# Decay-weight layout of the mLSTM head loop: 640-column tiles split into 512-column tiles plus a shared diagonal tile, with the code that consumes them and the pool of a small statistics tile

A Trainium2 kernel in Tile, reviewed for correctness before it was run.

## The reference

~~~python
import jax, jax.numpy as jnp
from jax import lax
import numpy as np
D_MODEL = 1024
BATCH = 1
SEQ = 512
DEPTH = 1
F_WIDTH = D_MODEL
F_GROUPS = 4
F_GROUP_DIM = F_WIDTH // F_GROUPS
M_WIDTH = 2 * D_MODEL
M_HEADS = 4
M_HEAD_DIM = M_WIDTH // M_HEADS
QKV_BLOCK = 4
CONV_K = 5
CHUNK = 128
N_BRANCHES = 2
EPS = 1e-6
IN_COLS = 2 * F_WIDTH + 3 * M_WIDTH + N_BRANCHES * D_MODEL
kernel_name = "hybrid_fnet_mlstm_gated_block"
def rmsnorm(x, w):
    xf = x.astype(jnp.float32)
    y = xf * lax.rsqrt(jnp.mean(xf * xf, axis=-1, keepdims=True) + EPS)
    return (y * w.astype(jnp.float32)).astype(x.dtype)
def fourier_mix(xf):
    b, s, _ = xf.shape
    xg = xf.astype(jnp.float32).reshape(b, s, F_GROUPS, F_GROUP_DIM)
    y = jnp.fft.fft2(xg, axes=(1, 3), norm="ortho").real
    return y.reshape(b, s, F_WIDTH).astype(xf.dtype)
def block_diag_proj(x, w):
    b, s, width = x.shape
    xb = x.reshape(b, s, width // QKV_BLOCK, QKV_BLOCK)
    return jnp.einsum('bsnc,ncd->bsnd', xb, w).reshape(b, s, width)
def centred_dwconv(x, w, bias):
    y = lax.conv_general_dilated(
        x, w[:, None, :], window_strides=(1,),
        padding=[(CONV_K // 2, CONV_K // 2)],
        dimension_numbers=('NWC', 'WIO', 'NWC'),
        feature_group_count=x.shape[-1])
    return y + bias
def mlstm_chunkwise(q, k, v, i_pre, log_f):
    b, h, s, d = q.shape
    nc = s // CHUNK
    def to_chunks(t):
        t = t.reshape(b, h, nc, CHUNK, *t.shape[3:])
        return jnp.moveaxis(t, 2, 0)
    xs = (to_chunks(q), to_chunks(k), to_chunks(v), to_chunks(i_pre), to_chunks(log_f))
    lower = jnp.tril(jnp.ones((CHUNK, CHUNK), dtype=bool))
    def step(carry, inp):
        c_st, n_st, m_st = carry
        qt, kt, vt, it, ft = inp
        bcum = jnp.cumsum(ft, axis=-1)
        dmat = bcum[..., :, None] - bcum[..., None, :] + it[..., None, :]
        dmat = jnp.where(lower, dmat, -jnp.inf)
        m_t = jnp.maximum(bcum + m_st[..., None], jnp.max(dmat, axis=-1))
        s_mat = jnp.einsum('bhtd,bhsd->bhts', qt, kt) * jnp.exp(dmat - m_t[..., None])
        inter = jnp.exp(bcum + m_st[..., None] - m_t)
        num = (jnp.einsum('bhts,bhsd->bhtd', s_mat, vt)
               + inter[..., None] * jnp.einsum('bhvk,bhtk->bhtv', c_st, qt))
        den = jnp.sum(s_mat, axis=-1) + inter * jnp.einsum('bhk,bhtk->bht', n_st, qt)
        h_out = num / jnp.maximum(jnp.abs(den), jnp.exp(-m_t))[..., None]
        g = bcum[..., -1]
        w_log = g[..., None] - bcum + it
        m_new = jnp.maximum(g + m_st, jnp.max(w_log, axis=-1))
        decay = jnp.exp(g + m_st - m_new)
        ws = jnp.exp(w_log - m_new[..., None])
        c_new = decay[..., None, None] * c_st + jnp.einsum('bhs,bhsv,bhsk->bhvk', ws, vt, kt)
        n_new = decay[..., None] * n_st + jnp.einsum('bhs,bhsk->bhk', ws, kt)
        return (c_new, n_new, m_new), h_out
    init = (jnp.zeros((b, h, d, d), jnp.float32),
            jnp.zeros((b, h, d), jnp.float32),
            jnp.zeros((b, h), jnp.float32))
    _, hs = lax.scan(step, init, xs)
    return jnp.moveaxis(hs, 0, 2).reshape(b, h, s, d)
def setup_inputs(seed: int = 0) -> dict:
    key = jax.random.key(seed)
    ks = jax.random.split(key, 24)
    def nrm(k, shape, scale):
        return jax.random.normal(k, shape, jnp.float32) * scale
    gate_in = 3 * M_WIDTH
    f_bias = jnp.broadcast_to(jnp.linspace(3.0, 6.0, M_HEADS, dtype=jnp.float32), (DEPTH, M_HEADS))
    nb = M_WIDTH // QKV_BLOCK
    return {
        "x": nrm(ks[0], (BATCH, SEQ, D_MODEL), 1.0),
        "norm_w": 1.0 + nrm(ks[1], (DEPTH, D_MODEL), 0.02),
        "w_in": nrm(ks[2], (DEPTH, D_MODEL, IN_COLS), D_MODEL ** -0.5),
        "w_fourier": nrm(ks[3], (DEPTH, F_WIDTH, D_MODEL), F_WIDTH ** -0.5),
        "conv_w": nrm(ks[4], (DEPTH, CONV_K, M_WIDTH), CONV_K ** -0.5),
        "conv_b": nrm(ks[5], (DEPTH, M_WIDTH), 0.02),
        "w_q": nrm(ks[6], (DEPTH, nb, QKV_BLOCK, QKV_BLOCK), QKV_BLOCK ** -0.5),
        "w_k": nrm(ks[7], (DEPTH, nb, QKV_BLOCK, QKV_BLOCK), QKV_BLOCK ** -0.5),
        "w_v": nrm(ks[8], (DEPTH, nb, QKV_BLOCK, QKV_BLOCK), QKV_BLOCK ** -0.5),
        "w_igate_fwd": nrm(ks[9], (DEPTH, gate_in, M_HEADS), 0.1 * gate_in ** -0.5),
        "b_igate_fwd": nrm(ks[10], (DEPTH, M_HEADS), 0.1),
        "w_fgate_fwd": nrm(ks[11], (DEPTH, gate_in, M_HEADS), 0.1 * gate_in ** -0.5),
        "b_fgate_fwd": f_bias + nrm(ks[12], (DEPTH, M_HEADS), 0.01),
        "w_igate_bwd": nrm(ks[13], (DEPTH, gate_in, M_HEADS), 0.1 * gate_in ** -0.5),
        "b_igate_bwd": nrm(ks[14], (DEPTH, M_HEADS), 0.1),
        "w_fgate_bwd": nrm(ks[15], (DEPTH, gate_in, M_HEADS), 0.1 * gate_in ** -0.5),
        "b_fgate_bwd": f_bias + nrm(ks[16], (DEPTH, M_HEADS), 0.01),
        "hnorm_w": 1.0 + nrm(ks[17], (DEPTH, M_WIDTH), 0.02),
        "skip_w": 1.0 + nrm(ks[18], (DEPTH, M_WIDTH), 0.02),
        "w_mlstm": nrm(ks[19], (DEPTH, M_WIDTH, D_MODEL), M_WIDTH ** -0.5),
        "w_out": nrm(ks[20], (DEPTH, D_MODEL, D_MODEL), D_MODEL ** -0.5),
        "final_norm_w": 1.0 + nrm(ks[21], (D_MODEL,), 0.02),
    }
def reference(x, norm_w, w_in, w_fourier, conv_w, conv_b, w_q, w_k, w_v,
              w_igate_fwd, b_igate_fwd, w_fgate_fwd, b_fgate_fwd,
              w_igate_bwd, b_igate_bwd, w_fgate_bwd, b_fgate_bwd,
              hnorm_w, skip_w, w_mlstm, w_out, final_norm_w):
    bsz, seq, _ = x.shape
    split_points = np.cumsum([F_WIDTH, F_WIDTH, M_WIDTH, M_WIDTH, M_WIDTH]).tolist()
    def to_heads(t):
        return jnp.transpose(t.reshape(bsz, seq, M_HEADS, M_HEAD_DIM), (0, 2, 1, 3)).astype(jnp.float32)
    for l in range(DEPTH):
        h = rmsnorm(x, norm_w[l])
        proj = h @ w_in[l]
        x_f, z_f, x_m, z_m, o_m, g_logits = jnp.split(proj, split_points, axis=-1)
        y_a = (fourier_mix(x_f) * jax.nn.silu(z_f)) @ w_fourier[l]
        x_c = jax.nn.silu(centred_dwconv(x_m, conv_w[l], conv_b[l]))
        q = block_diag_proj(x_c, w_q[l])
        k = block_diag_proj(x_c, w_k[l])
        v = block_diag_proj(x_m, w_v[l])
        qkv = jnp.concatenate([q, k, v], axis=-1)
        i_fwd = jnp.transpose(qkv @ w_igate_fwd[l] + b_igate_fwd[l], (0, 2, 1)).astype(jnp.float32)
        f_fwd = jax.nn.log_sigmoid(jnp.transpose(qkv @ w_fgate_fwd[l] + b_fgate_fwd[l], (0, 2, 1)).astype(jnp.float32))
        i_bwd = jnp.transpose(qkv @ w_igate_bwd[l] + b_igate_bwd[l], (0, 2, 1)).astype(jnp.float32)
        f_bwd = jax.nn.log_sigmoid(jnp.transpose(qkv @ w_fgate_bwd[l] + b_fgate_bwd[l], (0, 2, 1)).astype(jnp.float32))
        qh = to_heads(q) * (M_HEAD_DIM ** -0.5)
        kh = to_heads(k)
        vh = to_heads(v)
        h_fwd = mlstm_chunkwise(qh, kh, vh, i_fwd, f_fwd)
        h_bwd = jnp.flip(mlstm_chunkwise(jnp.flip(qh, 2), jnp.flip(kh, 2), jnp.flip(vh, 2),
                                         jnp.flip(i_bwd, 2), jnp.flip(f_bwd, 2)), 2)
        h_cell = jnp.transpose(h_fwd + h_bwd, (0, 2, 1, 3))
        h_cell = h_cell * jax.nn.sigmoid(o_m.astype(jnp.float32)).reshape(bsz, seq, M_HEADS, M_HEAD_DIM)
        h_cell = h_cell * lax.rsqrt(jnp.mean(h_cell * h_cell, axis=-1, keepdims=True) + EPS)
        h_cell = h_cell.reshape(bsz, seq, M_WIDTH).astype(x.dtype) * hnorm_w[l]
        y_b = ((h_cell + skip_w[l] * x_c) * jax.nn.silu(z_m)) @ w_mlstm[l]
        g_a, g_b = jnp.split(jax.nn.sigmoid(g_logits), N_BRANCHES, axis=-1)
        x = x + (g_a * y_a + g_b * y_b) @ w_out[l]
    return rmsnorm(x, final_norm_w)
_drawn_inputs = setup_inputs
def setup_inputs(seed=0):
    import zlib
    import numpy as np
    out = dict(_drawn_inputs(seed))
    spreads = {}
    factors = {'norm_w': 3.095,
     'conv_b': 3.349,
     'w_igate_fwd': 3.915,
     'b_igate_fwd': 64.0,
     'w_fgate_fwd': 8.0,
     'w_igate_bwd': 3.878,
     'b_igate_bwd': 26.019,
     'w_fgate_bwd': 8.0,
     'hnorm_w': 53.285,
     'skip_w': 25.273,
     'final_norm_w': 7.58}
    for name, (base, spread) in spreads.items():
        noise = np.random.default_rng([zlib.crc32(name.encode()), seed]).standard_normal(out[name].shape)
        drawn = base * np.exp(spread * noise) if base else spread * noise
        out[name] = __import__('jax').numpy.asarray(drawn.astype(out[name].dtype))
    for name, factor in factors.items():
        out[name] = (out[name] * factor).astype(out[name].dtype)
    return out
~~~

## The kernel before

This version passed the check below.

Parts that the change does not touch are left out, as marked.

~~~python
import math
from contextlib import ExitStack
import concourse.bass as bass
import concourse.tile as tile
from concourse import mybir
from concourse._compat import with_exitstack
F32 = mybir.dt.float32
F32R = mybir.dt.float32r
AF = mybir.ActivationFunctionType
ALU = mybir.AluOpType
AX = mybir.AxisListType
S = 512
D = 1024
P = 128
NH = 4
EPS = 1e-6
NRAW = 3
NG = 16
NB = 5
JOBS = (10, 13, 16, 22, 26, 29, 34, 37, 42, 45, 51, 56, 60)
NWARM = 13
XO = (4, 5, 6, 7, 8, 9, 10, 11, 12, 13, 14, 15, 0, 1, 2, 3)
NU0 = 3
RB_AT = (3, 6)
CONV_AT, DRAIN_AT = 4, 12
Z_FIRST = 3
SUMS_AT = ((0, 3), (0, 5), (1, 1), (1, 3))
LOW = ("ones", "mhalf", "warm", "vecs", "raw", "whi", "wlo", "consts", "rb", "rc", "rr", "ss", "fss", "gb")
HIGH = ("sz0", "sz1", "so0", "so1", "t2k")
V_NW, V_CB, V_CW, V_HN, V_SK = 0, 8, 24, 104, 120
V_WQ, V_WV, V_WK, V_WKR, V_END = 136, 200, 264, 328, 584
C_ID, C_MASK, C_BSEL, C_SEL, C_END = 0, 128, 160, 168, 296
F_CC, F_ST, F_ROW, F_END = 0, 514, 1026, 1155
@with_exitstack
def hybrid_block(ctx: ExitStack, tc, xT, xn, first, units, blocks, vecs, gates, gbias, consts, dft, fnw, out):
    nc = tc.nc
    te, ve, se, gp = nc.tensor, nc.vector, nc.scalar, nc.gpsimd
    pools = {}
    def open_pool(key, side):
        guard = tc.tile_pool(name=f"pool_{key}", bufs=1, side=side, reuse_waits="tile")
        pools[key] = (guard, guard.__enter__())
    def close_pool(key):
        pools.pop(key)[0].__exit__(None, None, None)
    open_pool("low", "left")
    open_pool("work", "left")
    open_pool("edge", "right")
    pools["edge"][1].tile([P, 24], F32, tag="edge", name="edge", bufs=1)
    open_pool("high", "right")
    open_pool("wide", "right")
    ps = ctx.enter_context(tc.tile_pool(name="ps", bufs=4, space=bass.MemoryType.PSUM))
    dram = ctx.enter_context(tc.tile_pool(name="sums", bufs=1, space=bass.MemoryType.DRAM))
    count = [0]
    def tl(tag, shape, dtype=F32, bufs=1, pool=None, shift=0):
        count[0] += 1
        if pool is None:
            pool = "wide" if tag[:2] in ("sa", "sb") else "gw" if tag in ("gwh", "gwl") else "low" if tag in LOW else "high" if tag in HIGH else "work"
        n = math.prod(shape[1:])
        t = pools[pool][1].tile([shape[0], -(-(n + shift) // 64) * 64], dtype, tag=tag, name=f"{tag}_{count[0]}", bufs=bufs)
        t = t[:, shift : shift + n]
        if len(shape) == 2:
            return t
        names = "abcd"[: len(shape) - 1]
        return t.rearrange(f"p ({' '.join(names)}) -> p {' '.join(names)}", **dict(zip(names, shape[1:])))
    def bank(tag, cols=512, rows=P):
        count[0] += 1
        return ps.tile([rows, cols], F32, tag=tag, name=f"{tag}_{count[0]}", bufs=4)
    def t2k(dtype=F32, cols=S):
        return tl("t2k", [P, cols], dtype, bufs=3)
    def pin(ins, on=True):
        return tc.keep_in_program_order(ins) if on else ins
    def hi_of(dst, src, scale=1.0, pinned=False):
        pin(se.activation(dst, src, AF.Copy, scale=scale), pinned)
    def lo_of(dst, src, hi, pinned=False):
        pin(ve.tensor_tensor(out=dst, in0=src, in1=hi.bitcast(F32), op=ALU.subtract), pinned)
# ... lines 75 to 79 left out
    sums = {(b, k): dram.tile([P, 4 * S], F32, tag=f"sum{b}{k}", name=f"sum{b}{k}") for b in range(NB) for k in range(4)}
    def blk(n, name):
        cs = slice((n % 4) * S, (n % 4 + 1) * S)
        if name[0] == "s":
            return sums[n // 4, int(name[1]) - 1][:, cs]
        return blocks[n // 4, {"a11": 0, "a12": 1, "a21": 2, "a22": 3}[name]][:, cs]
    seq = []
    for n in range(NG):
        seq += [(n, "a11"), (n - 1, "s3"), (n, "s1"), (n, "a12"), (n, "s2"), (n - 1, "a22"), (n, "s4")]
    seq = [blk(n, name) for n, name in seq if n >= 0]
    plan = [[units[i]] for i in range(64)] + [seq[i : i + 2] for i in range(0, len(seq), 2)]
    first_pair, last_pair = 64, len(plan)
    plan += [[blk(NG - 1, "s3")], [units[64]], [blk(NG - 1, "a22")]] + [[units[i]] for i in range(65, 72)]
    for name in ("a11", "s1", "a12", "s2", "s4", "s3", "a22"):
        src = sums[4, int(name[1]) - 1] if name[0] == "s" else blocks[4, {"a11": 0, "a12": 1, "a22": 3}[name]]
        plan += [[src[:, 1024 * n : 1024 * n + 1024]] for n in range(2)]
    nplan = len(plan)
    raws, items = {}, []
    state = {"raw": 0, "split": 0, "job": 0, "at": 0}
    def fetch():
        i = state["raw"]
        if i < nplan:
            raws[i] = tl("raw", [P, 1024], bufs=NRAW)
            if len(plan[i]) == 1:
                w = plan[i][0].shape[1]
                pin(nc.sync.dma_start(raws[i][:, 0:w], plan[i][0]))
            else:
                for n, src in enumerate(plan[i]):
                    pin(nc.sync.dma_start(raws[i][:, n * S : (n + 1) * S], src))
            state["raw"] += 1
    def raw_unit(i):
        while state["raw"] <= i:
            fetch()
        return raws.pop(i)
    def prepare():
        i = state["split"]
        r = raw_unit(i)
        extra = i >= first_pair and i % 4 >= 2
        hi = tl("gwh" if extra else "whi", [P, 1024], F32R, bufs=2)
        lo = tl("gwl" if extra else "wlo", [P, 1024], F32R, bufs=2)
        w = 1024 if len(plan[i]) == 2 else plan[i][0].shape[1]
        hi_of(hi[:, 0:w], r[:, 0:w], pinned=i <= NU0 + 2)
# ... lines 122 to 136 left out
    def unit():
# ... lines 138 to 143 left out
        return items.pop(0)
    ones = tl("ones", [P, P])
    gp.memset(ones, 1.0)
    mhalf = tl("mhalf", [P, 1])
    gp.memset(mhalf, -0.5)
    xt = [tl(f"{('vhi', 'vlo')[k // 4]}{k % 4}", [P, S]) for k in range(8)]
    vc = tl("vecs", [P, V_WKR])
    starts = [tl("raw", [P, 1024], bufs=NRAW)]
    nc.scalar.dma_start(vc[:, 0:8], vecs[:, 0:8])
    nc.scalar.dma_start(starts[0][:, 0:256], first[0][:, 0:256])
    nc.scalar.dma_start(starts[0][:, 256:768], first[0][:, 256:768])
    nc.sync.dma_start(xt[0], xT[0])
    warm = tl("warm", [P, 1])
    pin(se.activation(warm, mhalf, AF.Silu))
    junk = bank("wk")
    for n in range(NWARM):
        te.matmul(junk[:, 0:P], ones, ones, start=True, stop=True)
    def col(o):
        return vc[:, o : o + 1]
# ... lines 163 to 166 left out
    def split_x(k):
        hi_of(hv(x_hi, k), xt[k], scale=col(V_NW + k), pinned=True)
        pin(ve.scalar_tensor_tensor(out=hv(x_lo, k), in0=xt[k], scalar=col(V_NW + k), in1=hv(x_hi, k).bitcast(F32),
                                    op0=ALU.mult, op1=ALU.subtract))
    firsts = []
    state["raw"] = state["split"] = NU0
# ... lines 173 to 294 left out
    def proj(hooks={}, pinned=False):
        wh, wl = unit()
        acc = bank("acc")
        for k in range(8):
            if k in hooks:
                hooks[k]()
            ks = slice(k * P, (k + 1) * P)
            mm3(acc, wh[:, ks], wl[:, ks], hv(x_hi, k), hv(x_lo, k), k == 0, k == 7, pinned or any(at <= k for at in hooks))
        return acc
    def evac(dst, acc, func=None, pinned=False):
        pin(ve.tensor_tensor(out=dst, in0=acc, in1=rb, op=ALU.mult), pinned)
        if func:
            se.activation(dst, dst, func)
# ... lines 308 to 343 left out
    for d in range(1, Z_FIRST):
        z_unit(d)
        if d == 1:
            gate_mm(pending[::-1])
    a_col = tl("a_col", [P, 4, 64])
    em_r = tl("em_r", [P, S], F32R)
    mx_r = tl("mx_r", [P, S], F32R)
    bsel = tl("bsel", [P, 8], F32R)
    def gate_chain():
        gb = tl("gb", [64, 2])
        pin(nc.sync.dma_start(gb, gbias))
        graw = t2k()
        se.activation(graw, gate_ps, AF.Copy)
# ... lines 357 to 360 left out
        for j, t in enumerate((ig, z)):
            sp = bank("acc", rows=64)
            te.matmul(sp, ident_c[:, C_SEL + 64 * j : C_SEL + 64 * j + 64], graw, start=True, stop=True)
            se.activation(t[0:32, :], sp[0:32, :], AF.Identity, bias=gb[0:32, j : j + 1])
            se.activation(t[32:64, ::-1], sp[32:64, :], AF.Identity, bias=gb[32:64, j : j + 1])
        se.activation(e, z, AF.Abs)
        se.activation(e, e, AF.Exp, scale=-1.0)
        ve.tensor_scalar(out=u, in0=e, scalar1=1.0, scalar2=None, op0=ALU.add)
        ve.scalar_tensor_tensor(out=w, in0=u, scalar=-1.0, in1=e, op0=ALU.add, op1=ALU.subtract)
# ... lines 370 to 372 left out
        fc = e
        ve.tensor_tensor_scan(out=fc, data0=ones[0:64, 0:1].to_broadcast([64, S]), data1=w, initial=0.0,
                              op0=ALU.mult, op1=ALU.add)
        a, mx = u, z
        ve.tensor_tensor(out=a, in0=ig, in1=fc, op=ALU.subtract)
# ... lines 378 to 388 left out
    def gate_cols(an):
        tp = bank("acc", cols=256)
        for b in range(4):
            te.transpose(tp[:, b * 64 : (b + 1) * 64], an[:, b * P : (b + 1) * P], ident[0:64, 0:64])
        ve.tensor_copy(a_col.rearrange("p b r -> p (b r)"), tp)
    half = tl("half", [P, 2, 2])
    gp.memset(half, 0.0)
    for dr in range(2):
        gp.memset(half[:, dr, dr : dr + 1], 1.0)
    half_r = tl("half_r", [P, 2, P], F32R)
    pin(se.activation(half_r.rearrange("p r (j m) -> p r j m", j=2), half.unsqueeze(3).to_broadcast([P, 2, 2, 64]), AF.Copy))
    u_hi, u_lo = {}, {}
    for h in range(NH):
        c0 = 4 * h
        mb = tl("t2k", [P, 4, 32, 4], bufs=3)
        mh = tl("mhi", [P, 4, P], F32R)
        ml = tl("mlo", [P, 4, P], F32R)
        mk = mask.unsqueeze(1).unsqueeze(3).to_broadcast([P, 4, 32, 4])
        ve.tensor_tensor(out=mb, in0=m4[:, c0 : c0 + 4, :].unsqueeze(2).to_broadcast([P, 4, 32, 4]), in1=mk, op=ALU.mult)
        mbf = mb.rearrange("p i n c -> p i (n c)")
        hi_of(mh, mbf)
        lo_of(ml, mbf, mh)
        xh, xl, qh, ql = [], [], [], []
        for d in range(4):
            if h == 0:
                xh.append(kept[d][0])
                xl.append(kept[d][1])
                continue
            a_, b_ = tl(f"phi{d}", [P, S], F32R), tl(f"plo{d}", [P, S], F32R)
            hi_of(a_, xc[c0 + d])
            lo_of(b_, xc[c0 + d], a_)
            xh.append(a_)
            xl.append(b_)
        for d in range(4):
            acc = bank("wk")
            mm3(acc, mh[:, d, :], ml[:, d, :], xh[d], xl[d], True, True)
            a_, b_ = tl(f"vhi{d}", [P, S], F32R), tl(f"vlo{d}", [P, S], F32R)
            hi_of(a_, acc)
            lo_of(b_, acc, a_)
            qh.append(a_)
            ql.append(b_)
        next_job()
        if h == 0:
            rows = gate_chain()
        vb = tl("mhi", [P, 4, 32, 4])
        gp.tensor_tensor(out=vb, in0=wview(V_WV)[:, c0 : c0 + 4, :].unsqueeze(2).to_broadcast([P, 4, 32, 4]), in1=mk, op=ALU.mult)
        vbf = vb.rearrange("p i n c -> p i (n c)")
        def decay():
            ws = [tl(f"wf{b}", [P, 640]) for b in range(4)]
            for dr in range(2):
                bc = bank("acc")
                te.matmul(bc, bsel[:, 4 * dr + h : 4 * dr + h + 1].to_broadcast([P, P]), mx_r, start=True, stop=True)
                for b in range(4):
                    n = (b + 1) * P
                    o, s = (slice(n, 640), slice(b * P, S)) if dr == 0 else (slice(0, n), slice(0, n))
                    r = 32 * dr + h
                    se.activation(ws[b][:, o], bc[:, s], AF.Exp, scale=-1.0, bias=a_col[:, b, r : r + 1])
            for b in range(4):
                n = (b + 1) * P
                blk = ws[b][:, n : n + P]
                gp.affine_select(out=blk, in_=blk, compare_op=ALU.is_ge, fill=0.0, base=0,
                                 pattern=[[1, P]], channel_multiplier=-1)
                blk = ws[b][:, n - P : n]
                gp.affine_select(out=blk, in_=blk, compare_op=ALU.is_ge, fill=0.0, base=0,
                                 pattern=[[-1, P]], channel_multiplier=1)
            return ws
        if h > 0:
            ws = decay()
        sps = []
        for b in range(4):
            sp = bank("wk")
            bs = slice(b * P, (b + 1) * P)
            for d in range(4):
                mm3(sp, xh[d][:, bs], xl[d][:, bs], qh[d], ql[d], d == 0, d == 3)
            sps.append(sp)
        next_job()
        if h > 0:
            sz.clear()
        else:
            for d in range(Z_FIRST, 4):
                z_unit(d)
            gate_cols(rows)
            ws = decay()
        ops = [bank("acc") for _ in range(4)]
        def o_part(n, w, pieces):
            wh, wl = w
            for k2, t in pieces:
                k = 2 * n + k2
                ts = slice(t * P, (t + 1) * P)
                ks = slice(k2 * S, (k2 + 1) * S)
                te.matmul(ops[t], hv(x_hi, k)[:, ts], wh[:, ks], start=k == 0, stop=False)
                te.matmul(ops[t], hv(x_hi, k)[:, ts], wl[:, ks], start=False, stop=False)
                te.matmul(ops[t], hv(x_lo, k)[:, ts], wh[:, ks], start=False, stop=k == 7)
        PIECES = [(k2, t) for k2 in range(2) for t in range(4)]
        def o_unit(n):
            o_part(n, unit(), PIECES)
        o_unit(0)
        so2 = [tl(f"so{n}", [P, 2, S]) for n in range(2)]
        so = [so2[t // 2][:, t % 2, :] for t in range(4)]
        def o_gate():
            for t in range(4):
                se.activation(so[t], ops[t], AF.Sigmoid, scale=rc[:, t : t + 1])
        for b in range(4):
            n = (b + 1) * P
            ve.tensor_tensor(out=ws[b][:, 0:n], in0=sps[b][:, 0:n], in1=ws[b][:, 0:n], op=ALU.mult)
            ve.tensor_tensor(out=ws[b][:, n:640], in0=sps[b][:, n - P : S], in1=ws[b][:, n:640], op=ALU.mult)
        sf, sb_ = t2k(), t2k()
        for acc, first, rest, off in ((sf, 0, (1, 2, 3), P), (sb_, 3, (2, 1, 0), 0)):
            for b in rest:
                n = (b + 1) * P
                rng = slice(n - P, S) if off else slice(0, n)
                wr = slice(n, 640) if off else slice(0, n)
                if b == rest[0]:
                    full = slice(P, 640) if off else slice(0, S)
                    keep = slice(0, P) if off else slice(n, S)
                    keepw = slice(P, 2 * P) if off else slice(n, S)
                    ve.tensor_copy(acc[:, keep], ws[first][:, keepw])
                    fr = slice(2 * P, 640) if off else slice(0, n)
                    ve.tensor_tensor(out=acc[:, rng], in0=ws[first][:, fr], in1=ws[b][:, wr], op=ALU.add)
                else:
                    ve.tensor_tensor(out=acc[:, rng], in0=acc[:, rng], in1=ws[b][:, wr], op=ALU.add)
        o_unit(1)
        early = 3 if h == 0 else 0
        w2 = unit()
        o_part(2, w2, PIECES[:early])
        em, bc, den = tl("phi2", [P, S]), bank("wk"), bank("wk")
        halves = [slice(0, 64), slice(64, 128)]
        bw = tl("plo2", [P, 2, 64], F32R)
        se.activation(bw, bsel.bitcast(F32).rearrange("p (r i) -> p r i", r=2)[:, :, h : h + 1].to_broadcast([P, 2, 64]), AF.Copy)
        te.matmul(bc, bw.rearrange("p r m -> p (r m)"), em_r, start=True, stop=True)
        for dr, acc in enumerate((sf, sb_)):
            sh, sl = tl(f"vhi{3 - dr}", [P, S], F32R), tl(f"vlo{3 - dr}", [P, S], F32R)
            hi_of(sh, acc)
            lo_of(sl, acc, sh)
            for part, rr in enumerate((sh, sl)):
                te.matmul(den, half_r[:, dr, :], rr,
                          start=dr == 0 and part == 0, stop=dr == 1 and part == 1)
        se.activation(em, bc, AF.Exp, scale=-1.0)
        r = t2k()
        se.activation(r, den, AF.Abs)
        ve.tensor_tensor(out=r, in0=r, in1=em, op=ALU.max)
        ve.reciprocal(out=r, in_=r)
        rs = [tl(t, [P, S]) for t in ("phi3", "plo3")]
        for dr in range(2):
            for hp in halves:
                se.activation(rs[dr][hp], r[halves[dr]], AF.Copy)
        o_part(2, w2, PIECES[early:])
        whi, wlo = [], []
        for b in range(4):
            n = (b + 1) * P
            ve.tensor_tensor(out=ws[b][:, n:640], in0=rs[0][:, n - P : S], in1=ws[b][:, n:640], op=ALU.mult)
            ve.tensor_tensor(out=ws[b][:, 0:n], in0=rs[1][:, 0:n], in1=ws[b][:, 0:n], op=ALU.mult)
            ve.tensor_tensor(out=ws[b][:, n - P : n], in0=ws[b][:, n - P : n], in1=ws[b][:, n : n + P], op=ALU.add)
            a_, b_ = tl(f"phi{b}", [P, 640], F32R), tl(f"plo{b}", [P, 640], F32R)
            hi_of(a_, ws[b])
            lo_of(b_, ws[b], a_)
            whi.append(a_)
            wlo.append(b_)
        vh, vl = [], []
        for b in range(4):
            vp = bank("wk")
            for d in range(4):
                ds = slice(d * P, (d + 1) * P)
                te.matmul(vp[:, ds], xm[c0 + d][:, b * P : (b + 1) * P], vbf[:, d, :], start=True, stop=True)
            a_, b_ = tl(f"vhi{b}", [P, S], F32R), tl(f"vlo{b}", [P, S], F32R)
            hi_of(a_, vp)
            lo_of(b_, vp, a_)
            vh.append(a_)
            vl.append(b_)
        o_unit(3)
        o_gate()
        if h > 0:
            z_unit(0)
        ss = tl("ss", [P, 4], bufs=2)
        for t in range(4):
            pv = bank("wk")
            for b in range(4):
                o = (t if t <= b else t + 1) * P
                mm3(pv, whi[b][:, o : o + P], wlo[b][:, o : o + P], vh[b], vl[b], b == 0, b == 3)
            ve.tensor_tensor(out=so[t], in0=pv, in1=so[t], op=ALU.mult)
            sq = t2k()
            se.activation(sq, so[t], AF.Square, accum_out=ss[:, t : t + 1])
            r = tl("rr", [P, 1], bufs=4)
            gp.tensor_scalar(out=r, in0=ss[:, t : t + 1], scalar1=1.0 / 512, scalar2=EPS, op0=ALU.mult, op1=ALU.add)
            gp.tensor_tensor(out=r, in0=r, in1=mhalf, op=ALU.pow)
            ve.tensor_scalar(out=so[t], in0=so[t], scalar1=r, scalar2=None, op0=ALU.mult)
        for d in range(4):
            if h > 0 and d > 0:
                z_unit(d)
            c = c0 + d
            se.activation(xc[c], xc[c], AF.Copy, scale=col(V_SK + c))
        for d in range(4):
            c = c0 + d
            tp = bank("wk")
            for t in range(4):
                te.transpose(tp[:, t * P : (t + 1) * P], so[t][:, d * P : (d + 1) * P], ident)
            uu = t2k()
            ve.scalar_tensor_tensor(out=uu, in0=tp, scalar=col(V_HN + c), in1=xc[c], op0=ALU.mult, op1=ALU.add)
            ve.tensor_tensor(out=uu, in0=uu, in1=sz[d], op=ALU.mult)
            u_hi[c] = tl(f"sa{c}", [P, S], F32R)
            u_lo[c] = tl(f"sb{c}", [P, S], F32R)
            hi_of(u_hi[c], uu)
            lo_of(u_lo[c], uu, u_hi[c])
    close_pool("work")
    for key in ("yb", "late", "build"):
        open_pool(key, "left")
    t_hi = [tl(f"th{k}", [P, 4, 256], F32R, pool="late", shift=8) for k in range(4)]
    t_lo = [tl(f"tl{k}", [P, 4, 256], F32R, pool="late", shift=8) for k in range(4)]
    b_hi = [tl(f"bh{k}", [P, 3, 256], F32R, pool="late", shift=8) for k in range(4)]
    b_lo = [tl(f"bl{k}", [P, 3, 256], F32R, pool="late", shift=8) for k in range(4)]
    def block_sums(k):
        xr = tl("xr", [P, 2, S], pool="build", bufs=2)
        ts = tl("xs", [P, 4, 256], pool="build", bufs=2)
        for a in range(2):
            gp.dma_start(xr[:, a], xT[k + 4 * a])
            pin(ve.scalar_tensor_tensor(out=xr[:, a], in0=xr[:, a], scalar=col(V_NW + k + 4 * a), in1=rb, op0=ALU.mult, op1=ALU.mult))
        b11, b12, b21, b22 = (xr[:, a, 256 * t : 256 * t + 256] for a in range(2) for t in range(2))
        ve.tensor_tensor(out=ts[:, 0], in0=b11, in1=b12, op=ALU.subtract)
        ve.tensor_tensor(out=ts[:, 2], in0=b22, in1=b12, op=ALU.subtract)
        for o, i0, i1 in ((1, ts[:, 0], b22), (3, ts[:, 1], b21)):
            ve.scalar_tensor_tensor(out=ts[:, o], in0=i0, scalar=-1.0, in1=i1, op0=ALU.mult, op1=ALU.subtract)
        for h_, l_, src in ((b_hi[k][:, 0], b_lo[k][:, 0], b11), (b_hi[k][:, 1:3], b_lo[k][:, 1:3], xr[:, 1].rearrange("p (t c) -> p t c", t=2)),
                            (t_hi[k], t_lo[k], ts)):
# ... lines 612 to 614 left out
    for q in range(2):
        accs = [bank("acc") for _ in range(4)]
        for n in range(8):
            if (q, n) in SUMS_AT:
# ... lines 619 to 623 left out
            for k in range(8):
                j, c = (n, k) if n < 4 else (2 * (n % 2) + k // 4, 4 * (n // 2) + k % 4)
                ks = slice(k * P, (k + 1) * P)
                mm3(accs[j], wh[:, ks], wl[:, ks], u_hi[c], u_lo[c], c == 0, c == 15)
            if n >= 6:
# ... lines 629 to 635 left out
    def block():
# ... lines 637 to 639 left out
        return held.pop(0)
    def product(acc, xh, xl, n, first):
        wh, wl = block()
        for k in range(4):
            ks = slice(k * P, (k + 1) * P)
            mm3(acc, wh[:, ks], wl[:, ks], xh[k][:, n], xl[k][:, n], first and k == 0, k == 3, group=False)
    def seventh():
        X, out1, p5, func, then = prev[0]
        product(X, t_hi, t_lo, 2, False)
        o = out1[:, 256:512]
        ve.scalar_tensor_tensor(out=o, in0=X, scalar=-1.0, in1=p5, op0=ALU.mult, op1=ALU.subtract)
        if func:
            se.activation(o, o, func)
    def fourth():
        X, out1, p5, func, then = prev.pop(0)
        product(X, t_hi, t_lo, 3, False)
        se.activation(out1[:, 0:256], X, func or AF.Copy, scale=-1.0)
        if then:
            then()
    def group(out0, out1, func=None, then=None):
        X = bank("acc")[:, 0:256]
        p1, u2, p5 = (tl(t, [P, 256], pool="late", bufs=n) for t, n in (("p1", 1), ("u2", 1), ("p5", 2)))
        product(X, b_hi, b_lo, 0, True)
        se.activation(p1, X, AF.Copy)
        if prev:
            seventh()
        Z = bank("wk")[:, 0:256]
        product(Z, t_hi, t_lo, 0, True)
        se.activation(p5, Z, AF.Copy)
        Y = bank("wk")[:, 0:256]
# ... lines 670 to 680 left out
    def pair():
        return [tl("pr", [P, S], pool="pair", bufs=4) for _ in range(2)]
    def gate_b(j, ts):
        def then():
            for n in range(2):
                ve.tensor_tensor(out=mg[j + n], in0=mg[j + n], in1=ts[n], op=ALU.mult)
        return then
    for j in range(0, 8, 2):
# ... lines 689 to 700 left out
    def stage1(g, xf):
# ... lines 702 to 717 left out
        ve.tensor_copy(fo[:, :, 255:256], xo[:, :, 128:129])
        uv = tl("uv", [P, 514], pool="dft", bufs=2)
        ul = tl("ul", [1, 129], pool="dft", bufs=2)
        p1 = bank("wk")
        for n, o in enumerate((0, 129)):
            for c in range(2):
                te.matmul(p1[:, 129 * n : 129 * n + 129], fe[:, c, o : o + P], d_ch[:, c, 0:129], start=c == 0, stop=c == 1)
        se.activation(uv[:, 0:258], p1[:, 0:258], AF.Copy)
        p2 = bank("wk")
        for n in range(2):
            for c in range(2):
# ... lines 729 to 739 left out
    def stage2(g, uv, ul):
        ab = bank("wk")
        te.matmul(ab[:, 0:257:2], uv[:, 0:128], ev, start=True, stop=False)
        te.matmul(ab[:, 0:257:2], ul[:, 0:128], d_row, start=False, stop=True)
# ... lines 744 to 754 left out
    def middle():
        cr = bank("wk")
        te.matmul(cr[:, 0:257:2], mid[:, 0, :], ev, start=True, stop=False)
        te.matmul(cr[:, 0:257:2], mid_l, d_row, start=False, stop=True)
# ... lines 759 to 775 left out
    def gate_f(js, ts):
        def then():
# ... lines 778 to 782 left out
            for j, s_ in zip(js, ts):
                y = ys.pop(j)
                ve.tensor_tensor(out=y, in0=y, in1=s_, op=ALU.mult)
                f_hi[j] = tl(f"fh{j}", [P, S], F32R, pool="five")
                f_lo[j] = tl(f"fl{j}", [P, S], F32R, pool="five")
# ... lines 788 to 805 left out
    def m_split(key, src):
        shape = [src.shape[0]] + list(src.shape[1:])
        hi, lo = (tl(f"m{key[0]}{x}{key[1]}", shape, F32R, pool="last") for x in "hl")
        hi_of(hi, src)
        lo_of(lo, src, hi)
        return hi, lo
    mb, mt = {}, {}
    for j in range(8):
        ga = gates_a[j]
        wh, wl = unit()
        acc = bank("acc")
        for k in range(8):
            ks = slice(k * P, (k + 1) * P)
            mm3(acc, wh[:, ks], wl[:, ks], f_hi[k], f_lo[k], k == 0, k == 7)
        if j == 0:
            fourth()
            held.clear()
            for key in ("pair", "late"):
                close_pool(key)
            open_pool("last", "left")
        ve.tensor_tensor(out=ga, in0=acc, in1=ga, op=ALU.mult)
        ve.tensor_tensor(out=ga, in0=ga, in1=mg[j], op=ALU.add)
        if j < 4:
            mb[0, j] = m_split(("a", j), ga[:, 0:256])
            t0s[j] = tl(f"mx{j}", [P, 256], pool="last")
            ve.tensor_tensor(out=t0s[j], in0=ga[:, 0:256], in1=ga[:, 256:512], op=ALU.subtract)
            mt[0, j] = m_split(("b", j), t0s[j])
        else:
            k = j - 4
            hi, lo = m_split(("c", k), ga)
            for n in range(2):
                mb[1 + n, k] = hi[:, 256 * n : 256 * n + 256], lo[:, 256 * n : 256 * n + 256]
            ts = tl("ms", [P, 3, 256], pool="last", bufs=2)
            b12, b21, b22 = gates_a[k][:, 256:512], ga[:, 0:256], ga[:, 256:512]
            ve.scalar_tensor_tensor(out=ts[:, 0], in0=t0s[k], scalar=-1.0, in1=b22, op0=ALU.mult, op1=ALU.subtract)
            ve.tensor_tensor(out=ts[:, 1], in0=b22, in1=b12, op=ALU.subtract)
            ve.scalar_tensor_tensor(out=ts[:, 2], in0=ts[:, 0], scalar=-1.0, in1=b21, op0=ALU.mult, op1=ALU.subtract)
            hi, lo = m_split(("d", k), ts)
            for n in range(3):
                mt[1 + n, k] = hi[:, n], lo[:, n]
    res = {}
    for n, (t, half) in enumerate([(0, 0), (1, 0), (2, 1), (3, 1), (2, 0), (3, 0), (0, 1), (1, 1)]):
        res[t, half] = tl(f"yb{n}", [P, S], pool="yb")
        nc.sync.dma_start(res[t, half], xn[t * P : (t + 1) * P, half * S : (half + 1) * S])
    rows = {}
    def part(t, half, cs):
        y = res[t, half][:, cs]
        sq = t2k()[:, 0 : cs.stop - cs.start]
        ss = tl("fss", [P, 1], bufs=4)
        se.activation(sq, y, AF.Square, scale=1.0 / 32.0, accum_out=ss)
        if t not in rows:
            rows[t] = tl("rr", [P, 1], bufs=4)
            gp.tensor_scalar(out=rows[t], in0=ss, scalar1=EPS, scalar2=None, op0=ALU.add)
        else:
            gp.tensor_tensor(out=rows[t], in0=rows[t], in1=ss, op=ALU.add)
        if t < 2 or half == 0:
            ve.tensor_tensor(out=y, in0=y, in1=fn[:, half * S + cs.start : half * S + cs.stop], op=ALU.mult)
    def finish(t, pinned=False):
        r = rows[t]
        gp.tensor_tensor(out=r, in0=r, in1=mhalf, op=ALU.pow)
        for half in range(2):
            y = res[t, half]
            if half == 0:
                pin(se.activation(y, y, AF.Copy, scale=r), pinned)
            elif t < 2:
                pin(ve.tensor_scalar(out=y, in0=y, scalar1=r, scalar2=None, op0=ALU.mult))
            else:
                ve.scalar_tensor_tensor(out=y, in0=y, scalar=r, in1=fn[:, half * S : (half + 1) * S], op0=ALU.mult, op1=ALU.mult)
            queue = nc.scalar if t == 1 and half == 0 else nc.sync
            queue.dma_start(out[t * P : (t + 1) * P, half * S : (half + 1) * S], y)
    full = slice(0, S)
    def wide_product(accs, ms, first, pieces, then):
        ws = [unit() for _ in range(2)]
        for t in range(2):
            ts = slice(t * P, (t + 1) * P)
            for cs in pieces[t]:
                for k in range(4):
                    wh, wl = (v[:, k % 2 * S + cs.start : k % 2 * S + cs.stop] for v in ws[k // 2])
                    h_, l_ = (v[:, ts] for v in ms[k])
                    acc = accs[t, cs.start][:, cs]
                    start, stop = first and k == 0, k == 3
                    te.matmul(acc, h_, wh, start=start, stop=False, skip_group_check=True)
                    te.matmul(acc, h_, wl, start=False, stop=False, skip_group_check=True)
                    te.matmul(acc, l_, wh, start=False, stop=stop, skip_group_check=True)
                then(t, cs)
    def add(accs, t0, half, op, last):
        def then(t, cs):
            y = res[t0 + t, half][:, cs]
            ve.tensor_tensor(out=y, in0=y, in1=accs[t, cs.start][:, cs], op=op)
            if last:
                part(t0 + t, half, cs)
            if last and half == 1 and cs.stop == S and t0 + t > 0:
                for n in ((0, 1) if t0 + t == 1 else (t0 + t,)):
                    finish(n, t0 + t == 1)
        return then
    whole = [[full], [full]]
    def banks(tag):
        return {(t, 0): bank(tag) for t in range(2)}
    def both(one, two):
        def then(t, cs):
# ... lines 906 to 910 left out
    X, Z, Y = banks("acc"), banks("wk"), banks("acc")
# ... lines 912 to 917 left out
    W = {(0, 0): bank("wk"), (1, 0): bank("acc"), (1, 256): bank("acc")}
    wide_product(W, blk4(mt, 3), True, [[full], [slice(0, 256), slice(256, S)]], add(W, 0, 1, ALU.subtract, True))
    for key in ("last", "yb", "low", "five", "four", "gw", "high", "edge"):
        close_pool(key)
def _layouts(inputs):
# ... lines 923 to 948 left out
    blocks = np.stack(pairs).reshape(4, 4, 2, 128, 2, 512).transpose(0, 2, 4, 3, 1, 5).reshape(4, 4, 128, 2048)
    wf = np.asarray(inputs["w_fourier"])[0][np.concatenate(fperm)]
    us += [wf[:, 128 * j : 128 * j + 128].reshape(8, 128, 128).transpose(1, 0, 2).reshape(128, 1024) for j in range(8)]
    wo = np.asarray(inputs["w_out"])[0]
    last = wo.reshape(2, 4, 128, 2, 512).transpose(3, 0, 2, 1, 4).reshape(1, 4, 128, 2048)
    blocks = np.concatenate([blocks, last])
    units = np.stack(us)
    first = units[0:3].reshape(3, 128, 4, 256).transpose(2, 1, 0, 3).reshape(4, 128, 768)
    x = np.asarray(inputs["x"])[0]
    xT = x.T.reshape(8, 128, 512)
    def per_ch(v):
        return np.asarray(v).reshape(-1, 128).T
    def blk(w):
        return np.asarray(w)[0].reshape(16, 128, 4).transpose(1, 0, 2).reshape(128, 64)
    cw = np.asarray(inputs["conv_w"])[0].T.reshape(16, 128, 5).transpose(1, 0, 2).reshape(128, 80)
    wkr = np.repeat(np.asarray(inputs["w_k"])[0].reshape(512, 16), 4, axis=0).reshape(16, 128, 16).transpose(1, 0, 2).reshape(128, 256)
    vecs = np.concatenate([per_ch(inputs["norm_w"][0]), per_ch(inputs["conv_b"][0]), cw, per_ch(inputs["hnorm_w"][0]),
                           per_ch(inputs["skip_w"][0]), blk(inputs["w_q"]), blk(inputs["w_v"]), blk(inputs["w_k"]), wkr], axis=1)
    gw = np.concatenate([np.asarray(inputs[n])[0] for n in ("w_igate_fwd", "w_igate_bwd", "w_fgate_fwd", "w_fgate_bwd")], axis=1)
    gates = np.stack([np.repeat(gw[2048 * j : 2048 * j + 2048].reshape(512, 4, 16).transpose(0, 2, 1).reshape(512, 64), 4, axis=0).reshape(16, 128, 64).transpose(1, 0, 2)
                      for j in range(3)], axis=1)
    gbias = np.zeros((64, 2), np.float32)
    for j, n in enumerate("if"):
        gbias[0:4, j] = np.asarray(inputs[f"b_{n}gate_fwd"])[0]
        gbias[32:36, j] = np.asarray(inputs[f"b_{n}gate_bwd"])[0]
    consts = np.zeros((128, C_END), np.float32)
    consts[:, C_ID : C_ID + 128] = np.eye(128)
    consts[np.arange(128), C_MASK + np.arange(128) // 4] = 1.0
    for dr in range(2):
        for h in range(4):
            consts[32 * dr + h, C_BSEL + 4 * dr + h] = 1.0
            consts[64 + 32 * dr + h, C_BSEL + 4 * dr + h] = 1.0
            for j in range(2):
                for part in range(4):
                    consts[32 * part + 8 * j + 4 * dr + h, C_SEL + 64 * j + 32 * dr + h] = 1.0
    sc = 1.0 / np.sqrt(512.0 * 256.0)
    c = np.arange(256)[:, None]
# ... lines 986 to 995 left out
    fnw = np.broadcast_to(np.asarray(inputs["final_norm_w"])[None, :], (128, 1024))
    return [("xT", xT), ("xn", x), ("first", first), ("units", units), ("blocks", blocks), ("vecs", vecs), ("gates", gates), ("gbias", gbias),
            ("consts", consts), ("dft", dft), ("fnw", fnw)]
def kernel(**inputs):
# ... lines 1000 to 1004 left out
    for name, a in _layouts(inputs):
        a = np.ascontiguousarray(a)
        arrays[f"in_{name}_dram"] = a
        args.append(nc.dram_tensor(f"in_{name}_dram", a.shape, mybir.dt.from_np(a.dtype), kind="ExternalInput").ap())
    args.append(nc.dram_tensor("out_0_dram", (S, D), F32, kind="ExternalOutput").ap())
# ... lines 1010 to 1014 left out
~~~

## The change

Each head kept four 640-column weight tiles in which the diagonal block appeared twice, once for the forward and once for the backward direction. The change keeps one 512-column tile per source block, indexed directly by target column, and gathers the four forward diagonal blocks in one tile `dg`. The multiplies, row sums and scaling are rewritten for this layout, and the value matmul reads its weights at `t * P`. The small `fss` tile moves from the `low` pool to the `last` pool to balance space.

~~~diff
--- before.py
+++ after.py
@@ -24,9 +24,9 @@
 RB_AT = (3, 6)
 CONV_AT, DRAIN_AT = 4, 12
 Z_FIRST = 3
 SUMS_AT = ((0, 3), (0, 5), (1, 1), (1, 3))
-LOW = ("ones", "mhalf", "warm", "vecs", "raw", "whi", "wlo", "consts", "rb", "rc", "rr", "ss", "fss", "gb")
+LOW = ("ones", "mhalf", "warm", "vecs", "raw", "whi", "wlo", "consts", "rb", "rc", "rr", "ss", "gb")
 HIGH = ("sz0", "sz1", "so0", "so1", "t2k")
 V_NW, V_CB, V_CW, V_HN, V_SK = 0, 8, 24, 104, 120
 V_WQ, V_WV, V_WK, V_WKR, V_END = 136, 200, 264, 328, 584
 C_ID, C_MASK, C_BSEL, C_SEL, C_END = 0, 128, 160, 168, 296
@@ -433,28 +433,32 @@
         vb = tl("mhi", [P, 4, 32, 4])
         gp.tensor_tensor(out=vb, in0=wview(V_WV)[:, c0 : c0 + 4, :].unsqueeze(2).to_broadcast([P, 4, 32, 4]), in1=mk, op=ALU.mult)
         vbf = vb.rearrange("p i n c -> p i (n c)")
         def decay():
-            ws = [tl(f"wf{b}", [P, 640]) for b in range(4)]
+            ws = [tl(f"wf{b}", [P, S]) for b in range(4)]
+            dg = tl("dg", [P, 4, P])
             for dr in range(2):
                 bc = bank("acc")
                 te.matmul(bc, bsel[:, 4 * dr + h : 4 * dr + h + 1].to_broadcast([P, P]), mx_r, start=True, stop=True)
                 for b in range(4):
                     n = (b + 1) * P
-                    o, s = (slice(n, 640), slice(b * P, S)) if dr == 0 else (slice(0, n), slice(0, n))
-                    r = 32 * dr + h
-                    se.activation(ws[b][:, o], bc[:, s], AF.Exp, scale=-1.0, bias=a_col[:, b, r : r + 1])
+                    bias = a_col[:, b, 32 * dr + h : 32 * dr + h + 1]
+                    if dr == 0:
+                        se.activation(dg[:, b], bc[:, n - P : n], AF.Exp, scale=-1.0, bias=bias)
+                    o = slice(0, n) if dr else slice(n, S)
+                    if o.stop > o.start:
+                        se.activation(ws[b][:, o], bc[:, o], AF.Exp, scale=-1.0, bias=bias)
             for b in range(4):
                 n = (b + 1) * P
-                blk = ws[b][:, n : n + P]
+                blk = dg[:, b]
                 gp.affine_select(out=blk, in_=blk, compare_op=ALU.is_ge, fill=0.0, base=0,
                                  pattern=[[1, P]], channel_multiplier=-1)
                 blk = ws[b][:, n - P : n]
                 gp.affine_select(out=blk, in_=blk, compare_op=ALU.is_ge, fill=0.0, base=0,
                                  pattern=[[-1, P]], channel_multiplier=1)
-            return ws
+            return ws, dg
         if h > 0:
-            ws = decay()
+            ws, dg = decay()
         sps = []
         for b in range(4):
             sp = bank("wk")
             bs = slice(b * P, (b + 1) * P)
@@ -467,10 +471,10 @@
         else:
             for d in range(Z_FIRST, 4):
                 z_unit(d)
             gate_cols(rows)
-            ws = decay()
-        ops = [bank("acc") for _ in range(4)]
+            ws, dg = decay()
+            ops = [bank("acc") for _ in range(4)]
         def o_part(n, w, pieces):
             wh, wl = w
             for k2, t in pieces:
                 k = 2 * n + k2
@@ -489,25 +493,21 @@
             for t in range(4):
                 se.activation(so[t], ops[t], AF.Sigmoid, scale=rc[:, t : t + 1])
         for b in range(4):
             n = (b + 1) * P
-            ve.tensor_tensor(out=ws[b][:, 0:n], in0=sps[b][:, 0:n], in1=ws[b][:, 0:n], op=ALU.mult)
-            ve.tensor_tensor(out=ws[b][:, n:640], in0=sps[b][:, n - P : S], in1=ws[b][:, n:640], op=ALU.mult)
+            ve.tensor_tensor(out=ws[b], in0=sps[b], in1=ws[b], op=ALU.mult)
+            ve.tensor_tensor(out=dg[:, b], in0=sps[b][:, n - P : n], in1=dg[:, b], op=ALU.mult)
         sf, sb_ = t2k(), t2k()
-        for acc, first, rest, off in ((sf, 0, (1, 2, 3), P), (sb_, 3, (2, 1, 0), 0)):
-            for b in rest:
-                n = (b + 1) * P
-                rng = slice(n - P, S) if off else slice(0, n)
-                wr = slice(n, 640) if off else slice(0, n)
-                if b == rest[0]:
-                    full = slice(P, 640) if off else slice(0, S)
-                    keep = slice(0, P) if off else slice(n, S)
-                    keepw = slice(P, 2 * P) if off else slice(n, S)
-                    ve.tensor_copy(acc[:, keep], ws[first][:, keepw])
-                    fr = slice(2 * P, 640) if off else slice(0, n)
-                    ve.tensor_tensor(out=acc[:, rng], in0=ws[first][:, fr], in1=ws[b][:, wr], op=ALU.add)
-                else:
-                    ve.tensor_tensor(out=acc[:, rng], in0=acc[:, rng], in1=ws[b][:, wr], op=ALU.add)
+        ve.tensor_copy(sf[:, 0:P], dg[:, 0])
+        ve.tensor_tensor(out=sf[:, P:S], in0=dg[:, 1:4].rearrange("p b c -> p (b c)"), in1=ws[0][:, P:S], op=ALU.add)
+        for b in (1, 2):
+            o = slice((b + 1) * P, S)
+            ve.tensor_tensor(out=sf[:, o], in0=sf[:, o], in1=ws[b][:, o], op=ALU.add)
+        ve.tensor_copy(sb_[:, 3 * P : S], ws[3][:, 3 * P : S])
+        ve.tensor_tensor(out=sb_[:, 0 : 3 * P], in0=ws[3][:, 0 : 3 * P], in1=ws[2][:, 0 : 3 * P], op=ALU.add)
+        for b in (1, 0):
+            o = slice(0, (b + 1) * P)
+            ve.tensor_tensor(out=sb_[:, o], in0=sb_[:, o], in1=ws[b][:, o], op=ALU.add)
         o_unit(1)
         early = 3 if h == 0 else 0
         w2 = unit()
         o_part(2, w2, PIECES[:early])
@@ -533,14 +533,17 @@
             for hp in halves:
                 se.activation(rs[dr][hp], r[halves[dr]], AF.Copy)
         o_part(2, w2, PIECES[early:])
         whi, wlo = [], []
+        dgf = dg.rearrange("p b c -> p (b c)")
+        ve.tensor_tensor(out=dgf, in0=rs[0], in1=dgf, op=ALU.mult)
         for b in range(4):
             n = (b + 1) * P
-            ve.tensor_tensor(out=ws[b][:, n:640], in0=rs[0][:, n - P : S], in1=ws[b][:, n:640], op=ALU.mult)
             ve.tensor_tensor(out=ws[b][:, 0:n], in0=rs[1][:, 0:n], in1=ws[b][:, 0:n], op=ALU.mult)
-            ve.tensor_tensor(out=ws[b][:, n - P : n], in0=ws[b][:, n - P : n], in1=ws[b][:, n : n + P], op=ALU.add)
-            a_, b_ = tl(f"phi{b}", [P, 640], F32R), tl(f"plo{b}", [P, 640], F32R)
+            if n < S:
+                ve.tensor_tensor(out=ws[b][:, n:S], in0=rs[0][:, n:S], in1=ws[b][:, n:S], op=ALU.mult)
+            ve.tensor_tensor(out=ws[b][:, n - P : n], in0=ws[b][:, n - P : n], in1=dg[:, b], op=ALU.add)
+            a_, b_ = tl(f"phi{b}", [P, S], F32R), tl(f"plo{b}", [P, S], F32R)
             hi_of(a_, ws[b])
             lo_of(b_, ws[b], a_)
             whi.append(a_)
             wlo.append(b_)
@@ -562,9 +565,9 @@
         ss = tl("ss", [P, 4], bufs=2)
         for t in range(4):
             pv = bank("wk")
             for b in range(4):
-                o = (t if t <= b else t + 1) * P
+                o = t * P
                 mm3(pv, whi[b][:, o : o + P], wlo[b][:, o : o + P], vh[b], vl[b], b == 0, b == 3)
             ve.tensor_tensor(out=so[t], in0=pv, in1=so[t], op=ALU.mult)
             sq = t2k()
             se.activation(sq, so[t], AF.Square, accum_out=ss[:, t : t + 1])
@@ -850,9 +853,9 @@
     rows = {}
     def part(t, half, cs):
         y = res[t, half][:, cs]
         sq = t2k()[:, 0 : cs.stop - cs.start]
-        ss = tl("fss", [P, 1], bufs=4)
+        ss = tl("fss", [P, 1], bufs=4, pool="last")
         se.activation(sq, y, AF.Square, scale=1.0 / 32.0, accum_out=ss)
         if t not in rows:
             rows[t] = tl("rr", [P, 1], bufs=4)
             gp.tensor_scalar(out=rows[t], in0=ss, scalar1=EPS, scalar2=None, op0=ALU.add)
~~~

## The check

The check is the build for the chip, then a run in the instruction-level simulator with its race detector on. The run must end, and the outputs must be finite and agree with the reference within bounds. The ways it can end:

A. it passes
B. a data race: two accesses to the same memory (SBUF, PSUM or DRAM) that nothing orders, a PSUM bank conflict among them
C. a semaphore race: a wait that different increments can meet, or an increment or clear that is not ordered with a wait and can change what the wait sees
D. deadlock or hang: instructions wait on each other for ever, whether the build finds the cycle, the simulator stops, or the run times out
E. NaN or inf turns up in an output or on the way
F. wrong values: finite, but they differ from the reference by more than the check allows
G. a read of memory that was never written or still holds another tile's data, or an access out of bounds
H. the build refuses the kernel: no space, an operand or instruction that the hardware rules do not allow, or a check of the builder such as low-precision accumulation
I. the chip stops the program with an error

## The review, before the run

**Layout of the weights.** For source block b, n = (b+1)·128. Direction 1 writes `ws[b][:, 0:n]`, and direction 0 writes `ws[b][:, n:S]` plus `dg[:, b]` from `bc[:, n - P : n]`. For b = 3 the forward tail is empty, and `if o.stop > o.start` skips it. Direction 1 then covers all 512 columns, so nothing is read unwritten.

**Masks.** On `dg` the pattern +1 with multiplier −1 keeps t ≥ s. On `ws[b][:, n - P : n]` the signs are opposite and keep t ≤ s. Both are right.

**Row sums.** In `sf`, block 0 is `dg[:, 0]` and blocks 1–3 are `dg[:, 1:4]` plus `ws[0]`. Then `ws[1]` is added from column 256 and `ws[2]` from column 384. In `sb_`, `ws[3]` covers 0:512, `ws[2]` 0:384, `ws[1]` 0:256 and `ws[0]` 0:128. Every (source, target) block is counted once.

**Scaling and product.** `dgf` column b·128 + c is target t, so multiplying by `rs[0]` is right. The diagonal is added after both factors, and `o = t * P` matches the new layout.

**PSUM operands.** The multiplies by `sps[b]` have one PSUM input and one SBUF input, which the Trainium skill's PSUM page allows for VectorE.

**Slots and space.** `phi3` and `plo3` hold `rs`. Their next tiles are first written at b = 3, after the last `rs` read. `dg` has one buffer, and its reads in one head end before the next head's `decay()` needs it. `wf*` shrinks by 2 KiB per partition in total and `dg` adds 2 KiB, while `phi*`/`plo*` shrink. `fss` moves 1 KiB into `last`, which is open whenever `part` runs.

**The accumulators of the o projection.** This place deserves the least trust. Previously `ops = [bank("acc") for _ in range(4)]` stood at the level of the head loop. It now stands inside the `else` of `if h > 0: sz.clear()`, so it runs only at h = 0.

No NameError follows, because `ops` is still bound at h = 1, 2 and 3. `o_part` and `o_gate` keep using the four tiles made in head 0. Each is started again by `start=k == 0` and read again by `se.activation(so[t], ops[t], AF.Sigmoid, ...)` in every head.

`bank` takes its tiles from `ps.tile(..., bufs=4)`, so tag `acc` has exactly four slots. A tile is released only after all its accessors, and the last accessor of `ops` is now `o_gate` of head 3. From `o_unit(0)` of head 0 until then, all four slots are held and none is free.

Head 1 needs `acc` slots in between. `decay()` asks twice through `bc = bank("acc")`, and each `z_unit` goes through `proj`, which does `acc = bank("acc")`. The wait closes into a cycle:

- `bc` of head 1 waits for a release of `ops`.
- That release waits for `o_gate` of head 3, which writes `so0`/`so1` (one buffer each).
- Those wait for the `so` tiles of earlier heads, which are used with `pv`.
- `pv` of head 1 needs `whi`/`wlo`, which come from `ws`, which needs `bc` of head 1.

The unit stream closes a second cycle. The weight splits have `bufs=2`, and head 1's `z_unit` must consume its unit before head 2's `o_unit` can get one. Reordering ready work cannot break either cycle.

If the slots were not a limit, the values would be right, since k = 0 restarts every bank and the write in the next head follows the previous sigmoid read. The failure is therefore slot exhaustion, found while the kernel is scheduled, before any simulated instruction. A less likely form is a builder refusal or a stale-tile error.

Chances: A 3%, B 1%, C 1%, D 86%, E 1%, F 2%, G 3%, H 3%, I 0%.

Forecast: D.

## The result

The version deadlocked.

~~~text
DeadlockException: Deadlock detected!
Tile acc_344_1731 (needed by I-1732, InstMatmult from kernel.py::441) is waiting for a slot of tag 'acc' of pool 'ps' (bufs=4); all of that tag's slots are held by acc_235_1292, acc_236_1293, acc_237_1294, acc_238_1295.
Tile wk_364_1897 (needed by I-1901, InstMatmult from kernel.py::518) is waiting for a slot of tag 'wk' of pool 'ps' (bufs=4); all of that tag's slots are held by wk_346_1754, wk_347_1767, wk_348_1780, wk_349_1793.
Tile whi_416_2166 (needed by I-2168, InstActivation from kernel.py::72) is waiting for a slot of tag 'whi' of pool 'pool_low' (bufs=2); all of that tag's slots are held by whi_394_2013, whi_399_2051.
Tile raw_422_2204 (needed by I-2205, InstDMACopy from kernel.py::105) is waiting for a slot of tag 'raw' of pool 'pool_low' (bufs=3); all of that tag's slots are held by raw_396_2017, raw_401_2055, raw_418_2170.
If the tiles on a line above must be live at the same time, raise bufs= for their tag or give some of them another tag.
  line 1013, in kernel: with tile.TileContext(nc, schedule_with_timeline_sim=True) as tc:
~~~

## The repair

A later version passed the same check. Against the failing version:

~~~diff
--- before.py
+++ after.py
@@ -467,19 +467,19 @@
             sps.append(sp)
         next_job()
         if h > 0:
             sz.clear()
         else:
             for d in range(Z_FIRST, 4):
                 z_unit(d)
             gate_cols(rows)
             ws, dg = decay()
-            ops = [bank("acc") for _ in range(4)]
+        ops = [bank("acc") for _ in range(4)]
         def o_part(n, w, pieces):
             wh, wl = w
             for k2, t in pieces:
                 k = 2 * n + k2
                 ts = slice(t * P, (t + 1) * P)
                 ks = slice(k2 * S, (k2 + 1) * S)
                 te.matmul(ops[t], hv(x_hi, k)[:, ts], wh[:, ks], start=k == 0, stop=False)
                 te.matmul(ops[t], hv(x_hi, k)[:, ts], wl[:, ks], start=False, stop=False)
                 te.matmul(ops[t], hv(x_lo, k)[:, ts], wh[:, ks], start=False, stop=k == 7)
~~~

## Why

**The fault.** The change indents one line by four spaces. `ops = [bank("acc") for _ in range(4)]` used to stand at the level of the head loop. It now ends the `else` of `if h > 0:` / `sz.clear()`, so it runs at h = 0 only. The name stays bound, and heads 1, 2 and 3 write and read the four tiles of head 0 through `o_part` and `o_gate`.

`bank` asks for `ps.tile(..., bufs=4)`, so four `ops` tiles are all the slots of tag `acc`. Before the change, the last reader of each set was `o_gate` of its own head, and it stands in code ahead of the next `acc` request that the printed lines make. After it, the last reader is `o_gate` of head 3.

**Holders and waiter in code order.** The holders acc_235 to acc_238 have four consecutive numbers, as the list comprehension gives. The printed lines ask for 64 tiles from there to the end of head 0, and for 29 more in head 1 up to `dg`. The four printed `unit()` calls in that stretch of head 0 add 12 if each takes one raw, one hi and one lo tile. That makes 238 + 64 + 29 + 12 = 343, and the next request, acc_344, is the first `bc` of head 1's `decay()`. Line 441 is its matmul. The holders therefore come first in code, then the waiter, then the later uses of `ops` that must finish before the holders are released.

**The cycle.** acc_344 waits for an `ops` slot. That slot waits for the `o_gate` calls of heads 2 and 3, which write `so0` and `so1`, one buffer each. Head 2's `so` tiles wait for head 1's, which the multiplies by `pv` and the transposes still read. `pv` needs `whi` and `wlo`, made from `ws` and `dg`, and both of those come from `bc`.

**The other message lines.** Counting on past the second `bc`, wk_346 to wk_349 are head 1's `sps`. Their readers are the multiplies into `ws` and `dg`, which also wait for `bc`. wk_364 is the later `bc` of `em, bc, den`, and line 518 is its matmul. By the same count whi_416 and raw_422 fall in head 1's `z_unit` calls, where the unit stream stops. The matmuls of `proj` that use up such units need `acc` slots as well.

**The repair.** It moves that one line back to the loop level and changes nothing else. Every head again takes fresh `ops` tiles, and their last reader precedes the next `acc` requests in code. This cures the cycle, and the version then passed. The 512-column `ws`, `dg`, the new sums, `o = t * P` and the `fss` pool stay as they were and passed with it, so they are not part of the fault.

The tool's advice to raise `bufs` has no room for tag `acc` or `wk`. Tags `acc` and `wk` take four banks each, and the Trainium skill's PSUM page gives eight banks per partition.

**Not settled.** The bodies of `unit`, `z_unit` and `next_job` are left out. Which matmuls still held whi_394 and whi_399 is therefore inferred. That these waits, and the wk one, have the same cause as the first rests on the one-line repair having cleared all four.

## On a chip

The builder raised the exception while scheduling, so there was no program to load and the chip could come to no harm from this version. This rests on the tool message; nothing was run on a chip.

## The review in hindsight

The review was right. The deciding step was to notice a line whose indentation alone had changed: it saw that `ops` now stood "inside the `else` of `if h > 0: sz.clear()`". It then asked how long the four tiles live instead of stopping at "No NameError follows". Setting `bufs=4` against four long-lived tiles left zero slots for `bc = bank("acc")`, and following `o_gate` through `so`, `pv`, `whi` and `ws` back to `bc` closed the cycle.

The message names the predicted waiter, the matmul of `decay()`, and four consecutively numbered `acc` tiles as holders. Its whi and raw lines agree with the stalled unit stream that the review gave as the second cycle. The review did not mention that the `sps` banks would jam tag `wk` too, but that is a consequence and not a second cause.

## What to carry to other kernels

In a change that edits the end of a branch, check the indentation of each line after it, above all tile requests. In Python the name set by a request that slides into a first-trip branch stays bound, and if later trips still use it, a per-trip tile quietly becomes one that lives until its last use on the last trip. For every tile used in a loop, find its last access over all trips, then count the free slots of its tag at the next request. When a deadlock message lists several waits, begin with the one whose holders are oldest in code: here, restoring that one tag's per-trip lifetime cleared all of them.
